# A change to a kernel

A Trainium2 kernel in Tile. Each change is traced through the code before it is run; then its result is given, and at the end why.

## The inputs

From the reference program:

~~~python
D_MODEL = 1024
BATCH = 1
SEQ = 1024
DEPTH = 1
DEC_BATCH = 8
DEC_SEQ = 16
PAST_LEN = 512
CHUNK = 64
Q_BLOCK = 128
H_G = 4
DK_G = 64
DV_G = 128
GATE_RANK = 16
GATE_TAU = 16.0
H_D = 4
DH_D = 64
DV_D = 2 * DH_D
D_FF = 2816
EPS = 1e-6
IN_SPLITS = (H_G * DK_G, H_G * DK_G, H_G * DV_G, GATE_RANK, H_G * DV_G,
             H_D * 2 * DH_D, H_D * 2 * DH_D, H_D * DV_D)
D_IN = H_G * DK_G * 2 + H_G * DV_G * 2 + GATE_RANK + H_D * 2 * DH_D * 2 + H_D * DV_D
MIX_WIDTH = H_G * DV_G + H_D * DV_D
kernel_name = "hybrid_gla_diffattn_streaming_step"
_drawn_inputs = setup_inputs
def setup_inputs(seed: int = 0) -> dict:
    key = jax.random.key(seed)
    ks = iter(jax.random.split(key, 40))
    nrm = lambda shape, scale: jax.random.normal(next(ks), shape, jnp.float32) * scale
    gain = lambda n: 1.0 + nrm((DEPTH, n), 0.05)
    return {
        "x_prompt": nrm((BATCH, SEQ, D_MODEL), 1.0),
        "x_sample": nrm((DEC_BATCH, DEC_SEQ, D_MODEL), 1.0),
        "state_gla": nrm((DEPTH, DEC_BATCH, H_G, DK_G, DV_G), 0.1),
        "cache_diff_k": nrm((DEPTH, DEC_BATCH, PAST_LEN, H_D, 2 * DH_D), 1.0),
        "cache_diff_v": nrm((DEPTH, DEC_BATCH, PAST_LEN, H_D, DV_D), 1.0),
        "w_in": nrm((DEPTH, D_MODEL, D_IN), D_MODEL ** -0.5),
        "w_gate_a2": nrm((DEPTH, GATE_RANK, H_G * DK_G), GATE_RANK ** -0.5),
        "b_gate_a": nrm((DEPTH, H_G * DK_G), 0.1),
        "gla_norm_g": gain(DV_G),
        "lambda_q1": nrm((DEPTH, DH_D), 0.1),
        "lambda_k1": nrm((DEPTH, DH_D), 0.1),
        "lambda_q2": nrm((DEPTH, DH_D), 0.1),
        "lambda_k2": nrm((DEPTH, DH_D), 0.1),
        "diff_norm_g": gain(DV_D),
        "w_out": nrm((DEPTH, MIX_WIDTH, D_MODEL), MIX_WIDTH ** -0.5),
        "mix_pre_g": gain(D_MODEL),
        "mix_post_g": gain(D_MODEL),
        "ffn1_pre_g": gain(D_MODEL),
        "ffn1_post_g": gain(D_MODEL),
        "ffn1_w_gate": nrm((DEPTH, D_MODEL, D_FF), D_MODEL ** -0.5),
        "ffn1_w_up": nrm((DEPTH, D_MODEL, D_FF), D_MODEL ** -0.5),
        "ffn1_w_down": nrm((DEPTH, D_FF, D_MODEL), D_FF ** -0.5),
        "ffn2_pre_g": gain(D_MODEL),
        "ffn2_post_g": gain(D_MODEL),
        "ffn2_w_gate": nrm((DEPTH, D_MODEL, D_FF), D_MODEL ** -0.5),
        "ffn2_w_up": nrm((DEPTH, D_MODEL, D_FF), D_MODEL ** -0.5),
        "ffn2_w_down": nrm((DEPTH, D_FF, D_MODEL), D_FF ** -0.5),
    }
def setup_inputs(seed=0):
    import zlib
    import numpy as np
    out = dict(_drawn_inputs(seed))
    spreads = {}
    factors = {}
    for name, (base, spread) in spreads.items():
        noise = np.random.default_rng([zlib.crc32(name.encode()), seed]).standard_normal(out[name].shape)
        drawn = base * np.exp(spread * noise) if base else spread * noise
        out[name] = __import__('jax').numpy.asarray(drawn.astype(out[name].dtype))
    for name, factor in factors.items():
        out[name] = (out[name] * factor).astype(out[name].dtype)
    return out
~~~

## The kernel

This version passes the check below. Parts that the changes do not touch are left out, as marked.

~~~python
from contextlib import ExitStack
import numpy as np
import concourse.bacc as _bacc
import concourse.bass as bass
import concourse.tile as tile
from concourse import bass_utils, mybir
from concourse.masks import make_identity
F32 = mybir.dt.float32
R = mybir.dt.float32r
U32 = mybir.dt.uint32
AF = mybir.ActivationFunctionType
ALU = mybir.AluOpType
AX = mybir.AxisListType
PSUM = bass.MemoryType.PSUM
D = 1024
FF = 2816
NJ = FF // 128
NT = 9
NTOK = NT * 128
SEQ = 1024
# ... lines 21 to 23 left out
EPS = 1e-6
NEG = -3e38
C_GQ, C_GK, C_GV, C_GR, C_GG, C_DQ, C_DK, C_DV = 0, 256, 512, 1024, 1040, 1552, 2064, 2576
def build(tc, nc, i, o, part="all"):
    st = ExitStack()
    pool = lambda name, bufs=1, es=st, **k: es.enter_context(
        tc.tile_pool(name=name, bufs=bufs, reuse_waits="tile", **k))
    dma = nc.sync.dma_start
    V, A, G, T = nc.vector, nc.scalar, nc.gpsimd, nc.tensor
    cst = pool("cst")
    sm = pool("sm", 4)
    gb = hp = xt = rawp = wp = pst = None
    sections = {}
    def open_mid():
        nonlocal gb, xt, rawp, wp
        e = sections["mid"] = ExitStack()
# ... lines 40 to 42 left out
        xt = pool("xt", 2, e)
    def open_right(mixer):
        nonlocal hp
        if "right" in sections:
            sections["right"].close()
        e = sections["right"] = ExitStack()
        if mixer:
            hp = e.enter_context(tc.tile_pool(name="hp", bufs=3, side="right", reuse_waits="tile"))
        else:
            return e.enter_context(tc.tile_pool(name="hf", bufs=1, side="right", reuse_waits="tile"))
    idt = cst.tile([128, 128], F32, name="idt")
    make_identity(nc, idt)
    nh = cst.tile([128, 4], F32, name="nh")
    G.memset(nh, -0.5)
    x1_d = tc.dram_tile((NTOK, D), F32, name="x1_d")
    x2_d = tc.dram_tile((NTOK, D), F32, name="x2_d")
    zt_d = tc.dram_tile((768, NTOK), F32, name="zt_d")
    pk_d = tc.dram_tile((NTOK, D), F32, name="pk_d")
    zv_d = tc.dram_tile((NTOK, 512), F32, name="zv_d")
    zg_d = tc.dram_tile((NTOK, 512), F32, name="zg_d")
    dq_d = tc.dram_tile((512, NTOK), F32, name="dq_d")
# ... lines 64 to 70 stand in the diff
    ys_o = o["y_sample"].rearrange("b s d -> (b s) d")
    rows = lambda ap, t: ap[t * 128:(t + 1) * 128, :]
    x_in = lambda t: rows(xp, t) if t < 8 else xs
    y_out = lambda t: rows(yp_o, t) if t < 8 else ys_o
    def gain(name):
        g = gb.tile([128, D], F32, name="gain")
        dma(out=g, in_=i[name].rearrange("l d -> (l d)").partition_broadcast(128))
        return g
    def rsq(ss, n, div=1.0, w=1):
        r = sm.tile([128, w], F32, name=f"r{w}")
# ... lines 81 to 92 stand in the diff
        A.copy(hi, src)
        V.tensor_tensor(out=lo, in0=src, in1=hi.bitcast(F32), op=ALU.subtract)
    def transposed(src, hi, lo, c0, nk, cols, banks=None):
        for q in range(0, nk, 4):
            pt = (banks or spare)()
            for k in range(4):
# ... lines 99 to 108 stand in the diff
    def postnorm(y, x, g, div, eng=None, junk=None):
        _, ss = sumsq(y, junk)
        r = rsq(ss, D, div)
        (eng or G).tensor_tensor(out=y, in0=y, in1=g, op=ALU.mult)
        V.scalar_tensor_tensor(out=y, in0=y, scalar=r, in1=x, op0=ALU.mult, op1=ALU.add)
    def load_x(src):
        x = xt.tile([128, D], F32, name="x")
        dma(out=x, in_=src)
        return x
    def new_h():
        return (hp.tile([128, 8, 384], R, name="hhi"), hp.tile([128, 8, 384], R, name="hlo"))
    def weight(src, p=None, eng=None):
        p = p or wp
        k, c = src.shape[1], src.shape[2]
        rw = rawp.tile([128, 1024], F32, name="rw")
        hi = p.tile([128, 1024], R, name="whi")
        lo = p.tile([128, 1024], R, name="wlo")
        v = lambda a: a[:, :k * c].rearrange("p (k c) -> p k c", k=k)
        dma(out=v(rw), in_=src)
        A.copy(hi[:, :k * c], rw[:, :k * c])
        (eng or V).tensor_tensor(out=lo[:, :k * c], in0=rw[:, :k * c], in1=hi.bitcast(F32)[:, :k * c], op=ALU.subtract)
        return v(hi), v(lo)
    def mm3(ps, a, b, first, last):
        T.matmul(ps, a[0], b[0], start=first, stop=False)
        T.matmul(ps, a[0], b[1], start=False, stop=False)
        T.matmul(ps, a[1], b[0], start=False, stop=last)
    def two(pair, *sl):
        return pair[0][sl], pair[1][sl]
    ALL = slice(None)
    tok = lambda t: slice(t * 128, t * 128 + 128)
    HT = 576
    def new_hc(p, names):
        return {a: (p.tile([128, 4, HT], R, name=a + "h"), p.tile([128, 4, HT], R, name=a + "l")) for a in names}
    def hc_part(pair, src, p, bank):
        w = 128 if p < 4 else 64
        pt = bank()
        for k in range(4):
# ... lines 146 to 159 stand in the diff
        wg, wu = kj(n + "_w_gate"), kj(n + "_w_up")
        wd = i[n + "_w_down"].rearrange("l (j p) d -> (l j) p d", p=128)
# ... lines 162 to 168 stand in the diff
            A.copy(hi, src)
            V.tensor_tensor(out=lo, in0=src, in1=hi.bitcast(F32), op=ALU.subtract)
        def wide(src):
            hi, lo = (fw.tile([128, 1024], R, name="w") for _ in range(2))
            split_w(src, hi, lo)
            return hi, lo
        def half(pair, c):
            return [x[:, c * 512:c * 512 + 512].rearrange("p (k c) -> p k c", k=4) for x in pair]
        rd = {}
        def load(j, cm):
            rg, ru = (fr.tile([128, 1024], F32, name="rw") for _ in range(2))
            for r, s in ((rg, wg), (ru, wu)):
                dma(out=r.rearrange("p (k c) -> p k c", k=8), in_=s[j])
            rd[j] = fr.tile([128, 1024], F32, name="rw")
            dma(out=rd[j], in_=wd[j])
            lo_, hi_ = slice(0, 512), slice(512, 1024)
            s12, s34 = (cm.tile([128, 1024], F32, name="cm") for _ in range(2))
            a1 = wide(rg)
            G.tensor_tensor(out=s12[:, lo_], in0=ru[:, lo_], in1=ru[:, hi_], op=ALU.add)
            G.tensor_tensor(out=s12[:, hi_], in0=s12[:, lo_], in1=rg[:, lo_], op=ALU.subtract)
            w12 = wide(s12)
            G.tensor_tensor(out=s34[:, lo_], in0=rg[:, lo_], in1=ru[:, lo_], op=ALU.subtract)
            G.tensor_tensor(out=s34[:, hi_], in0=rg[:, hi_], in1=s12[:, hi_], op=ALU.subtract)
            w34 = wide(s34)
            a22 = fw.tile([128, 1024], R, name="w")
            split_w(ru[:, hi_], a22[:, lo_], a22[:, hi_])
            W = {1: half(a1, 0), 2: half(a1, 1), 5: half(w12, 0), 6: half(w12, 1), 7: half(w34, 0), 3: half(w34, 1),
                 4: [a22[:, s].rearrange("p (k c) -> p k c", k=4) for s in (lo_, hi_)]}
            W["d"] = wide(rd[j])
            if j % 2:
                e, o_, m = rd.pop(j - 1), rd.pop(j), j // 2
                t12, t34 = (cm.tile([128, 1024], F32, name="cm") for _ in range(2))
                sub = lambda out, x, y: G.tensor_tensor(out=out, in0=x, in1=y, op=ALU.subtract)
                sub(t12[:, lo_], e[:, hi_], e[:, lo_])
                sub(t12[:, hi_], o_[:, hi_], t12[:, lo_])
                sub(t34[:, lo_], o_[:, hi_], e[:, hi_])
                sub(t34[:, hi_], o_[:, lo_], t12[:, hi_])
                for t_, pl in ((t12, slice(0, 2)), (t34, slice(2, 5, 2))):
# ... lines 207 to 212 stand in the diff
                cs = slice(s * 288, s * 288 + 288)
                for k in range(4):
                    for a, b in ((0, 0), (0, 1), (1, 0)):
                        T.matmul(ps[:, s, :288], A_[a][:, k], B_[b][:, k, cs], start=first and k == 0 and (a, b) == (0, 0),
                                 stop=k == 3 and a == 1, skip_group_check=not first)
        def gate_up(W, g, tm):
            bank = lambda: pb.tile([128, 2, 512], F32, name="b")
            buf = lambda nm: tm.tile([128, 2, 288], F32, name=nm)
            v = lambda ps: ps[:, :, :288]
            gv = lambda a: g[:, a].rearrange("p (s c) -> p s c", s=2)
            add = lambda x, ps: V.tensor_tensor(out=x, in0=x, in1=v(ps), op=ALU.add)
            X = bank()
            product(X, W[1], Hc["b11"], True)
            c11 = buf("c11")
            A.copy(c11, v(X))
            Y = bank()
            product(Y, W[2], Hc["b21"], True)
            add(c11, Y)
            A.activation(c11, c11, AF.Silu)
            product(X, W[6], Hc["t2"], False)
            c12 = buf("c12")
            A.copy(c12, v(X))
            Y = bank()
            product(Y, W[5], Hc["t1"], True)
            c22 = buf("c22")
            A.copy(c22, v(Y))
            product(X, W[7], Hc["t3"], False)
            add(c22, X)
            product(Y, W[3], Hc["b22"], False)
            add(c12, Y)
            A.activation(c12, c12, AF.Silu)
            product(X, W[4], Hc["t4"], False)
            V.tensor_tensor(out=gv(0), in0=c11, in1=v(X), op=ALU.mult)
            G.tensor_tensor(out=gv(1), in0=c12, in1=c22, op=ALU.mult)
        def sample_down(j, g, W, gs):
            hi, lo = (gs.tile([128, 2, 64], R, name=nm) for nm in ("gh", "gl"))
            split_t(hi, lo, g[:, :, 512:])
            if j == 0:
                acc.extend(pa.tile([128, 512], F32, name="pa") for _ in range(2))
            for h in range(2):
                cs = slice(h * 512, h * 512 + 512)
                for a, b in ((0, 0), (0, 1), (1, 0)):
                    T.matmul(acc[h], (hi, lo)[a].rearrange("p a c -> p (a c)"), W["d"][b][:, cs],
                             start=j == 0 and (a, b) == (0, 0), stop=j == NJ - 1 and a == 1)
        def g_sums(m, e, o_, cm):
            A1, B1, A2, B2 = e[:, 0, :512], e[:, 1, :512], o_[:, 0, :512], o_[:, 1, :512]
            s12, s34 = (cm.tile([128, 1024], F32, name="cm") for _ in range(2))
            lo_, hi_ = slice(0, 512), slice(512, 1024)
            G.tensor_tensor(out=s12[:, lo_], in0=B1, in1=B2, op=ALU.add)
            G.tensor_tensor(out=s12[:, hi_], in0=s12[:, lo_], in1=A1, op=ALU.subtract)
            G.tensor_tensor(out=s34[:, lo_], in0=A1, in1=B1, op=ALU.subtract)
            G.tensor_tensor(out=s34[:, hi_], in0=A2, in1=s12[:, hi_], op=ALU.subtract)
            for s_, pl in ((A1, place[1]), (A2, place[2]), (B2, place[4])):
# ... lines 266 to 286 stand in the diff
            gl_.append(g)
            sample_down(j, g, W, gs)
# ... lines 289 to 295 stand in the diff
        e1_close()
        if after:
            open_right(True)
        else:
            sections.pop("right").close()
# ... lines 301 to 307 stand in the diff
            A.copy(y[8][:, h * 512:h * 512 + 512], y8[h])
        gpost = gain(n + "_post_g")
        def operands(q, m, last):
            r = rawp.tile([128, 1024], F32, name="rw")
            if q > 3:
                dma(out=r, in_=gw_d[place[q], m])
            else:
                dma(out=r[:, :512], in_=gw_d[place[q], m, :, :512])
                dma(out=r[:, 512:], in_=wd[2 * m + (q > 1)][:, 512 * (q > 2):512 * (q > 2) + 512])
            hi, lo = (lw.tile([128, 1024], R, name="lw") if last else wp.tile([128, 1024], R, name=nm)
                      for nm in ("whi", "wlo"))
            split_w(r, hi, lo)
            return hi, lo
        def step(ps, q, m, ops, first, pairs=range(4)):
            hi, lo = ops
            for p in pairs:
                mms = [(x[:, tok(p)], z[:, 512:]) for x, z in ((hi, hi), (hi, lo), (lo, hi))]
                for c, (a, b) in enumerate(mms):
                    T.matmul(ps[p], a, b, start=first and m == 0 and c == 0, stop=m == NJ // 2 - 1 and c == 2,
                             skip_group_check=not first)
        def whole(ps, q, first):
            for m in range(NJ // 2):
                step(ps, q, m, operands(q, m, False), first)
        four = lambda nm: [p2.tile([128, 512], F32, name=nm) for _ in range(4)]
# ... lines 332 to 348 stand in the diff
            add(half_(p, 0), Y[p])
        whole(X, 6, False)
        for p in range(4):
            A.copy(half_(p, 1), X[p])
        Y = four("Y")
        whole(Y, 5, True)
        for p in range(4):
            A.copy(half_(p + 4, 1), Y[p])
        whole(X, 7, False)
        for p in range(4):
            add(half_(p + 4, 1), X[p])
        whole(Y, 3, False)
        for p in range(4):
            add(half_(p, 1), Y[p])
        if after:
            for m in range(NJ // 2):
# ... lines 365 to 381 stand in the diff
                ops.append(operands(4, m, True))
# ... lines 383 to 392 stand in the diff
        for m in range(n_main):
            while done < n_side and done * n_main < (m + 1) * n_side:
                next(side)
                done += 1
            next(main)
    w_in = i["w_in"].rearrange("l (k p) c -> p (l k) c", p=128)
    def load_trans(c0):
        return weight(w_in[:, :, c0:c0 + 128])
    def mm_trans(ps, W, h):
        for k in range(8):
            mm3(ps, two(W, ALL, k), two(h, ALL, k), k == 0, k == 7)
    def ev_qk(ps, s, n, b):
        if n < 2:
            A.copy(s, ps)
        else:
            A.mul(s, ps, 0.125)
        dma(out=zt_d[n * 128:n * 128 + 128, b * 384:b * 384 + 384], in_=s)
# ... lines 410 to 423 stand in the diff
        e0 = ExitStack()
        pst = pool("pst", 2, e0, space=PSUM)
        smp = pool("smp", 1, e0)
        kq = pool("kq", 1, e0)
        es = ExitStack()
        kv = pool("kv", 1, es)
        KS = [[(kv if p else kq).tile([128, 2, SEQ], R, name=f"ks{c}{p}") for c in range(2)] for p in range(2)]
        vS = [kv.tile([128, 512], F32, name=f"v{t}") for t in range(NT - 1)]
        ebl = smp.tile([128, 8, 2], F32, name="ebl")
        ebl8 = smp.tile([128, 2, NS], F32, name="ebl8")
        glag = smp.tile([128, 128], F32, name="glag")
        dma(out=glag, in_=bcast("gla_norm_g"))
        dng = smp.tile([128, 128], F32, name="dng")
        dma(out=dng, in_=bcast("diff_norm_g"))
# ... lines 438 to 440 left out
        for l, Hh in enumerate(lev):
            nb = 64 // Hh
            m = mk[:, l, :].rearrange("p (b r) -> p b r", r=Hh)
            G.affine_select(out=m, in_=m, compare_op=ALU.is_ge, fill=0.0, base=0,
                            pattern=[[-2 * Hh, nb], [0, Hh]], channel_multiplier=1)
            G.affine_select(out=m, in_=m, compare_op=ALU.is_ge, fill=0.0, base=Hh - 1,
                            pattern=[[2 * Hh, nb], [0, Hh]], channel_multiplier=-1)
        sel = kv.tile([128, 2], F32, name="sel")
        G.memset(sel, 0.0)
        XL = [kv.tile([128, 256], F32, name=f"XL{c}") for c in range(3)]
# ... lines 451 to 463 left out
        def nat(Wn, w, t, evac):
            W, step = Wn
            ps = psD.tile([128, 512], F32, name="pd")
# ... lines 467 to 469 left out
        def trans(W, b, evac):
            ps = psD.tile([128, 512], F32, name="pd")[:, :384]
            mm_trans(ps, W, H[b])
            evac(b, ps)
        def dense(units):
            ld = lambda u: load_trans(u[1]) if u[0] == "t" else load_nat(u[1], u[2])
            W = ld(units[0])
            for n, u in enumerate(units):
                Wn = ld(units[n + 1]) if n + 1 < len(units) else None
# ... lines 479 to 486 left out
                W = Wn
        def ev_gv(half):
            def f(t, ps):
                s = stg.tile([128, 384], F32, name="kt")
                A.copy(s[:, :256], ps)
                dma(out=rows(zv_d, t)[:, half * 256:half * 256 + 256], in_=s[:, :256])
# ... lines 493 to 495 left out
        def ev_dk(h):
            def f(b, ps):
                kt = stg.tile([128, 384], F32, name="kt")
                A.copy(kt, ps)
                n = 384 if b < 2 else 256
                cs = slice(b * 384, b * 384 + n)
                for c in range(2):
                    lo_p, hi_p = (slice(64, 128), slice(0, 64)) if c == 0 else (slice(0, 64), slice(64, 128))
                    K_ = KS[h // 2][c]
                    A.copy(K_[hi_p, h % 2, cs], kt[hi_p, :n])
                    V.tensor_tensor(out=K_[lo_p, h % 2, cs], in0=kt[hi_p, :n],
                                    in1=K_.bitcast(F32)[hi_p, h % 2, cs], op=ALU.subtract)
                if b == 2:
                    dma(out=sm_d[:, 0, tok(h)], in_=kt[:, 256:384])
                pt = pst.tile([128, 512], F32, name="pt")
                for q in range(3):
                    T.transpose(pt[:, tok(q)], kt[:, tok(q)], idt)
                kn = stg.tile([128, 3, 128], F32, name="kn")
                A.copy(kn, pt[:, :384].rearrange("p (q d) -> p q d", q=3))
                m = n // 128
                dma(out=nk_p[:, 3 * b:3 * b + m, h, :], in_=kn[:, :m, :])
                if b == 2:
                    dma(out=nk_s[:, h, :], in_=kn[:, 2, :])
            return f
        def ev_dq(h):
            def f(b, ps):
                qt = stg.tile([128, 384], F32, name="kt")
                A.mul(qt, ps, 0.125)
                n = 384 if b < 2 else 256
                dma(out=dq_d[h * 128:h * 128 + 128, b * 384:b * 384 + n], in_=qt[:, :n])
                if b == 2:
                    dma(out=sm_d[:, 1, tok(h)], in_=qt[:, 256:384])
# ... lines 528 to 530 left out
        def ev_dv(half):
            def f(t, ps):
                cs = slice(half * 256, half * 256 + 256)
                v = vS[t][:, cs] if t < 8 else stg.tile([128, 384], F32, name="kt")[:, :256]
                A.copy(v, ps)
                dma(out=(rows(nv_p, t) if t < 8 else nv_s)[:, cs], in_=v)
                if t == 8:
                    dma(out=sm_d[:, 2, cs], in_=v)
# ... lines 539 to 547 left out
            def f(t, ps):
                if off:
                    V.tensor_copy(grn[:, t, :], ps[:, :off])
                w = ps.shape[1] - off
                s = gt.tile([128, 272], F32, name="sg", bufs=2)
                A.activation(s[:, :w], ps[:, off:], AF.Silu)
                dma(out=rows(zg_d, t)[:, c0:c0 + w], in_=s[:, :w])
# ... lines 555 to 557 left out
        for _ in dense([("n", C_GR, 256, ev_gg(0, 16)), ("n", C_GR + 256, 272, ev_gg(240, 0))]):
            pass
        wa2 = gt.tile([16, 256], F32, name="wa2")
        dma(out=wa2, in_=i["w_gate_a2"].rearrange("l r c -> (l r) c"))
        ba = gt.tile([128, 2], F32, name="ba")
        dma(out=ba, in_=i["b_gate_a"].rearrange("l (a p) -> p (l a)", p=128))
# ... lines 564 to 568 left out
        for t in range(NT):
            pt = pst.tile([128, 512], F32, name="pt")
# ... lines 571 to 595 left out
        late = []
# ... lines 597 to 600 left out
        def gla_intra(t):
            L = TS if t == 8 else 128
            nb = 256 // L
# ... lines 604 to 606 left out
            kf, qf, bf, sp = z[:, :256], z[:, 256:512], z[:, 512:768], z[:, 768:]
# ... lines 608 to 622 left out
            for l, Hh in enumerate(lev):
# ... lines 624 to 629 left out
                X = XL[nl[0]]
# ... lines 631 to 663 left out
            def store():
                pt = pst.tile([128, 512], F32, name="pt")
# ... lines 666 to 671 left out
        lx = xt.tile([128, D], F32, name="xn")
        lam4 = lx[:, :256].rearrange("p (a d) -> p a d", a=4)
        for n, nm in enumerate(("lambda_q1", "lambda_k1", "lambda_q2", "lambda_k2")):
# ... lines 675 to 677 left out
        V.tensor_tensor(out=lt, in0=l4[:, :, 0, :], in1=l4[:, :, 1, :], op=ALU.mult)
        ls = sm.tile([128, 2, 2], F32, name="sums")[:, 0]
        V.tensor_reduce(ls, lt, axis=AX.X, op=ALU.add)
        A.activation(ls, ls, AF.Exp)
        neglam = smp.tile([128, 1], F32, name="neglam")
        V.scalar_tensor_tensor(out=neglam, in0=ls[:, 1:2], scalar=0.8 - 0.6, in1=ls[:, 0:1],
                               op0=ALU.subtract, op1=ALU.subtract)
        def attn(h, order):
# ... lines 686 to 691 left out
                qr = rawp.tile([128, 1024], F32, name="rw")[:, :256].rearrange("p (c t) -> p c t", c=2)
# ... lines 693 to 728 left out
            def flip(qi):
                w, rs = st1.pop(qi)
                wT = [ap_.tile([128, 4, 128], F32, name="wT", bufs=3) for _ in range(qi // 4 + 1)]
                for k0 in range(0, qi + 1, 4):
                    m = min(4, qi + 1 - k0)
                    pt = pst.tile([128, 512], F32, name="pt")
# ... lines 735 to 738 left out
            def values(qi):
                wT, rs = st2.pop(qi)
                pa = pst.tile([128, 512], F32, name="pt")
                for k in range(qi + 1):
                    T.matmul(pa[:, :128], wT[k // 4][:, k % 4, :], vS[k][:, tok(h)], start=k == 0, stop=k == qi)
                on = ap_.tile([128, 128], F32, name="on", bufs=2)
                V.tensor_scalar(on, pa[:, :128], rs[:, 0:1], None, op0=ALU.mult)
                ss = sm.tile([128, 1], F32, name="ss")
# ... lines 747 to 767 left out
        V.scalar_tensor_tensor(out=cf, in0=par[1], scalar=neglam, in1=par[0], op0=ALU.mult, op1=ALU.add)
        V.tensor_tensor(out=C[0], in0=C[0], in1=C[1], op=ALU.add)
# ... lines 770 to 779 left out
        def operands():
# ... lines 781 to 788 left out
            junk = f1[:, 1024:]
# ... lines 790 to 826 left out
        def gla_inter(t, mix):
# ... lines 828 to 894 left out
            ss = sm.tile([128, 4], F32, name="ss4")
# ... lines 896 to 903 left out
        def stream(s):
# ... lines 905 to 918 left out
            for h in range(4):
                pt = pst.tile([128, 512], F32, name="pt")
# ... lines 921 to 927 left out
            S = psY.tile([128, 512], F32, name="py")
# ... lines 929 to 941 left out
            A.activation(e[:, 512 + s * TS:512 + s * TS + TS], S2[:, :TS], AF.Exp, bias=mx[:, 0:1],
                         accum_out=sums[:, 1:2])
# ... lines 944 to 959 left out
        def sample_norm():
            oc = mp.tile([128, 4, 128], F32, name="oc", bufs=1)
            sq = junk
            ss = sm.tile([128, 4], F32, name="ss4")
# ... lines 964 to 970 left out
        def sample_flip(oc, mT):
            pt = pst.tile([128, 512], F32, name="pt")
            for a in range(4):
                T.transpose(pt[:, tok(a)], oc[:, a, :], idt)
            pv = pt.rearrange("p (a h r) -> p a h r", a=4, h=4)
            hi, lo, hf = (m[:, 4:8, :].rearrange("p h (a r) -> p a h r", a=4)
                          for m in (mT[0], mT[1], mT[0].bitcast(F32)))
            A.copy(hi, pv)
            V.tensor_tensor(out=lo, in0=pv, in1=hf, op=ALU.subtract)
        Wo += [weight(wo[:, k:k + 1, :], wp if k < 4 else wop) for k in range(2, 8)]
        gpost = gain("mix_post_g")
        gpre = gain(finish_gain)
# ... lines 983 to 985 left out
        def advance():
            if point[0] % 2 == 0 and streams:
                active.append(streams.pop(0))
# ... lines 989 to 992 left out
        def w_out(t, mT, last=False):
            y = mp.tile([128, D], F32, name="y")
            py = [psY.tile([128, 512], F32, name="py") for _ in range(2)] if last else []
            for a, b in [(k, hf) for k in range(8) for hf in range(2)] if last else \
                    [(k, hf) for hf in range(2) for k in range(8)]:
                if a == 0 and not last:
                    py.append(psY.tile([128, 512], F32, name="py"))
                cs = slice(b * 512, b * 512 + 512)
                mm3(py[b], two(mT, ALL, a), two(Wo[a], ALL, 0, cs), a == 0, a == 7)
                if a == 7:
                    A.copy(y[:, cs], py[b])
# ... lines 1004 to 1022 stand in the diff
        for n, t in enumerate(perm):
            mix = mp.tile([128, D], F32, name="mix", bufs=1)
            mT = mp.tile([128, 8, 128], R, name="mhi"), mp.tile([128, 8, 128], R, name="mlo")
            if t != 8:
                dma(out=mix[:, 512:], in_=rows(mix_d, t))
            gla_inter(t, mix)
            advance()
            if n == 8:
                transposed(mix, mT[0], mT[1], 0, 8, ALL, lambda: psU.tile([128, 512], F32, name="pu"))
            if prev:
                w_out(*prev)
            if oc is None and not active and not streams:
                oc = sample_norm()
            if n < 8:
                transposed(mix, mT[0], mT[1], 0, 4 if t == 8 else 8, ALL)
            if t == 8:
                sample_flip(oc, mT)
# ... lines 1040 to 1124 stand in the diff
          "gla_norm_g", "lambda_q1", "lambda_k1", "lambda_q2", "lambda_k2", "diff_norm_g", "w_out", "mix_pre_g",
          "mix_post_g", "ffn1_pre_g", "ffn1_post_g", "ffn1_w_gate", "ffn1_w_up", "ffn1_w_down", "ffn2_pre_g",
          "ffn2_post_g", "ffn2_w_gate", "ffn2_w_up", "ffn2_w_down")
OUTPUTS = {"y_prompt": (1, SEQ, D), "y_sample": (NS, TS, D), "state_p": (1, 1, 4, 64, 128),
           "new_k_p": (1, 1, SEQ, 4, 128), "new_v_p": (1, 1, SEQ, 4, 128), "state_s": (1, NS, 4, 64, 128),
           "new_k_s": (1, NS, TS, 4, 128), "new_v_s": (1, NS, TS, 4, 128)}
def kernel(**inputs):
    arrays = {n: np.ascontiguousarray(inputs[n]) for n in INPUTS}
    nc = _bacc.Bacc("TRN2", target_bir_lowering=False, num_devices=1, dynamic_dma_scratch_size=1024)
# ... lines 1134 to 1141 left out
~~~

## The check

Each version is built for the chip and then run in the instruction-level simulator with its race detector on. The run must end, and the outputs must be finite and agree with the reference within bounds. A version can fail by a data race, a semaphore race, a deadlock, NaN or inf, wrong values, a read of memory that it has not written, or a refusal by the build. The simulator fills memory that was never written with NaN and refuses most reads of bytes that still belong to an earlier tile. Tile gives a tile its slot at its first write; tiles of one tag take their slots in the order in which the code first writes them, while other ready work may be reordered; a deadlock over slots is found when the kernel is built.

## Change 1, to the kernel above

~~~diff
--- before.py
+++ after.py
@@ -64,7 +64,6 @@
     sm_d = tc.dram_tile((128, 3, 512), F32, name="sm_d")
     mix_d = tc.dram_tile((SEQ, 512), F32, name="mix_d")
     xn_d = tc.dram_tile((NTOK, D), F32, name="xn_d")
-    ts_d = tc.dram_tile((2 * 2 * 128, D), F32, name="ts_d")
     xp = i["x_prompt"].rearrange("b s d -> (b s) d")
     xs = i["x_sample"].rearrange("b s d -> (b s) d")
     yp_o = o["y_prompt"].rearrange("b s d -> (b s) d")
@@ -81,12 +80,10 @@
         V.tensor_scalar(r, ss, div * div / n, EPS * div * div, op0=ALU.mult, op1=ALU.add)
         G.tensor_tensor(out=r, in0=r, in1=nh[:, :w], op=ALU.pow)
         return r
-    def sumsq(x, xn=None, w=128):
+    def sumsq(x, xn=None):
         xn = xt.tile([128, D], F32, name="xn") if xn is None else xn
         ss = sm.tile([128, 1], F32, name="ss")
-        if w < 128:
-            V.memset(ss, 1.0)
-        A.activation(xn[:w], x, AF.Square, accum_out=ss[:w])
+        A.activation(xn, x, AF.Square, accum_out=ss)
         return xn, ss
     spare = lambda: pst.tile([128, 512], F32, name="pt")
     def split_t(hi, lo, src):
@@ -99,10 +96,10 @@
                 T.transpose(pt[:, k * 128:(k + 1) * 128], src[:, (q + k) * 128:(q + k + 1) * 128], idt)
             sl = (slice(None), slice(c0 + q, c0 + q + 4), cols)
             split_t(hi[sl], lo[sl], pt.rearrange("p (k t) -> p k t", k=4))
-    def scaled(x, g, out=None, xn=None, w=128):
-        xn, ss = sumsq(x[:w], xn, w)
+    def scaled(x, g, out=None, xn=None):
+        xn, ss = sumsq(x, xn)
         out = xn if out is None else out
-        V.scalar_tensor_tensor(out=out[:w], in0=x[:w], scalar=rsq(ss, D)[:w], in1=g[:w], op0=ALU.mult, op1=ALU.mult)
+        V.scalar_tensor_tensor(out=out, in0=x, scalar=rsq(ss, D), in1=g, op0=ALU.mult, op1=ALU.mult)
         return out
     def to_h(xn, h, tt, banks=None):
         transposed(xn, h[0], h[1], 0, 8, slice(tt * 128, tt * 128 + 128), banks)
@@ -146,14 +143,26 @@
             T.transpose(pt[:, k * w:k * w + w], src[:w, k * 128:k * 128 + 128], idt[:w, :w])
         sl = (slice(None), slice(None), slice(p * 128, p * 128 + w))
         split_t(pair[0][sl], pair[1][sl], pt[:, :4 * w].rearrange("p (k t) -> p k t", k=4))
+    def hc_tile(Hc, x, t, bank):
+        for c in range(2):
+            if t < 8:
+                hc_part(Hc[("b11", "b21", "x4", "b22")[2 * (t // 4) + c]], x[:, c * 512:c * 512 + 512], t % 4, bank)
+                continue
+            pt = bank()
+            for k in range(4):
+                T.transpose(pt[:, tok(k)], x[:, c * 512 + k * 128:c * 512 + k * 128 + 128], idt)
+            pv = pt.rearrange("p (k a t) -> p k a t", k=4, a=2)
+            for a, nm in enumerate((("b11", "x4"), ("b21", "b22"))[c]):
+                hi, lo = (z[:, :, 512:] for z in Hc[nm])
+                split_t(hi, lo, pv[:, :, a])
     def pair_sums(xa, xb, w=128):
         a1, a2, b1, b2 = (x[:w, c:c + 512] for x in (xa, xb) for c in (0, 512))
-        sub = lambda o_, x, y: G.tensor_tensor(out=o_, in0=x, in1=y, op=ALU.subtract)
-        sub(a1, b1, a1)
-        sub(b1, b2, b1)
-        sub(b2, b2, a1)
-        sub(a2, a2, b2)
-    def ffn(n, Hc, start, x_src, finish, after=None, tail=None):
+        sub = lambda e, o_, x, y: e.tensor_tensor(out=o_, in0=x, in1=y, op=ALU.subtract)
+        sub(V, a1, b1, a1)
+        sub(G, b1, b2, b1)
+        sub(V, b2, b2, a1)
+        sub(G, a2, a2, b2)
+    def ffn(n, hf, Hc, start, x_src, finish, after=None, tail=None):
         gw_d = tc.dram_tile((7, NJ // 2, 128, 1024), F32, name=n + "_gw")
         place = {5: 0, 6: 1, 7: 2, 3: 3, 4: 4, 1: 5, 2: 6}
         kj = lambda nm: i[nm].rearrange("l (k p) (j c) -> (l j) p k c", p=128, c=128)
@@ -162,7 +171,7 @@
         e1 = ExitStack()
         fr = pool("fr", 4, e1)
         fw = pool("fw", 12, e1)
-        Hc = {**Hc, **new_hc(pool("hb", 1, e1), ("t1", "t3", "t4"))}
+        Hc = {**Hc, **new_hc(pool("hb", 1, e1), ("t1", "t2", "t3"))}
         pb = pool("pb", 3, e1, space=PSUM)
         pa = pool("pa", 2, e1, space=PSUM)
         def split_w(src, hi, lo):
@@ -207,6 +216,22 @@
                     dma(out=gw_d[pl, m, :, 512:].rearrange("i p c -> p i c"),
                         in_=t_.rearrange("p (i c) -> p i c", i=2))
             return W
+        def load_plain(j):
+            rg, ru = (fr.tile([128, 1024], F32, name="rw") for _ in range(2))
+            for r, s in ((rg, wg), (ru, wu)):
+                dma(out=r.rearrange("p (k c) -> p k c", k=8), in_=s[j])
+            rd[j] = fr.tile([128, 1024], F32, name="rw")
+            dma(out=rd[j], in_=wd[j])
+            return [[half(w, 0), half(w, 1)] for w in (wide(rg), wide(ru))]
+        def plain(W, g, tm, a):
+            v = lambda ps: ps[:, :, :288]
+            gu = [pb.tile([128, 2, 512], F32, name="b") for _ in range(2)]
+            for ps, w in zip(gu, W):
+                product(ps, w[0], Hc[("b11", "x4")[a]], True)
+                product(ps, w[1], Hc[("b21", "b22")[a]], False)
+            s = tm.tile([128, 2, 288], F32, name="c11")
+            A.activation(s, v(gu[0]), AF.Silu)
+            V.tensor_tensor(out=g[:, a].rearrange("p (s c) -> p s c", s=2), in0=s, in1=v(gu[1]), op=ALU.mult)
         acc = []
         def product(ps, A_, B_, first):
             for s in range(2):
@@ -266,21 +291,46 @@
                 dma(out=gw_d[pl, m, :, :512], in_=s_)
             for s_, pl in ((s12, slice(0, 2)), (s34, slice(2, 4))):
                 dma(out=gw_d[pl, m, :, :512].rearrange("i p c -> p i c"), in_=s_.rearrange("p (i c) -> p i c", i=2))
-        nb = [0]
-        def start_bank():
-            nb[0] += 1
-            return pa.tile([128, 512], F32, name="pa")
-        es = ExitStack()
-        start(Hc, es, start_bank)
-        es.close()
         es = ExitStack()
         cm = pool("cm", 3, es)
         gp = pool("gp", 2, es)
         tm = pool("tm", 1, es)
         gs = pool("gs", 2, es)
-        W = load(0, cm)
-        gl_, late = [], None
-        for j in range(NJ):
+        row = lambda: fw.tile([128, 1024], F32, name="w")
+        bank1 = lambda: pa.tile([128, 512], F32, name="pa")
+        def bank2():
+            return pb.tile([128, 2, 512], F32, name="b")[:, 0]
+        if start:
+            start(Hc, (0, 1, 2, 8, 3), row, lambda: cm.tile([128, 1024], F32, name="cm"), bank2)
+        W = load_plain(0)
+        rd0 = rd[0]
+        g = gp.tile([128, 2, HT], F32, name="g")
+        plain(W, g, tm, 0)
+        if start:
+            start(Hc, (4, 5, 6, 7), row, None, bank1)
+        Wn = load(1, cm)
+        rest = []
+        for p in (0, 1, 4, 2, 3):
+            w = 128 if p < 4 else 64
+            xa, xb = row(), row()
+            dma(out=xa[:w], in_=rows(xn_d, p) if p < 4 else xn_d[SEQ:SEQ + 64, :])
+            dma(out=xb[:w], in_=rows(xn_d, p + 4) if p < 4 else xn_d[SEQ + 64:, :])
+            pair_sums(xa, xb, w)
+            for nm, x, c in (("t2", xb, 512), ("t1", xa, 0), ("t3", xb, 0)):
+                hc_part(Hc[nm], x[:, c:c + 512], p, bank1)
+            t4_d = rows(xn_d, p) if p < 4 else xn_d[SEQ:SEQ + 64, :]
+            dma(out=t4_d[:, 512:], in_=xa[:w, 512:])
+            rest.append((t4_d, w, p))
+        plain(W, g, tm, 1)
+        Hc["t4"] = new_hc(hf, ("x4",))["x4"]
+        for t4_d, w, p in rest:
+            x = row()
+            dma(out=x[:w, 512:], in_=t4_d[:, 512:])
+            hc_part(Hc["t4"], x[:, 512:], p, bank1)
+        sample_down(0, g, {"d": wide(rd0)}, gs)
+        gl_ = [g]
+        for j in range(1, NJ):
+            W = Wn
             Wn = load(j + 1, cm) if j + 1 < NJ else None
             g = gp.tile([128, 2, HT], F32, name="g")
             gate_up(W, g, tm)
@@ -289,7 +339,6 @@
             if j % 2:
                 g_sums(j // 2, *gl_, cm)
                 gl_ = []
-            W = Wn
         es.close()
         y8 = acc
         e1_close = e1.close
@@ -301,7 +350,9 @@
         open_mid()
         e2 = ExitStack()
         yp = pool("yp", 1, e2)
-        lw = pool("lw", 10 if after else 22, e2)
+        lw = pool("lw", 8 if after else 22, e2)
+        hs = pool("hs", 2, e2)
+        junk = yp.tile([128, D], F32, name="junk")
         p2 = pool("p2", 4, e2, space=PSUM)
         y = [yp.tile([128, D], F32, name=f"y{t}") for t in range(NT)]
         for h in range(2):
@@ -332,17 +383,36 @@
         bank = lambda: p2.tile([128, 512], F32, name="Y")
         half_ = lambda t, h: y[t][:, h * 512:h * 512 + 512]
         add = lambda o_, ps: V.tensor_tensor(out=o_, in0=o_, in1=ps, op=ALU.add)
-        def done(t, eng=G):
+        def done(t):
             x = load_x(x_src(t))
-            postnorm(y[t], x, gpost, 2.0, eng)
-            finish(t, y[t])
+            postnorm(y[t], x, gpost, 2.0, G, junk)
+            return finish(t, y[t], junk)
+        xl, s2 = {}, {}
+        def ahead(t):
+            xl[t] = load_x(x_src(t))
+            ss = yp.tile([128, 1], F32, name=f"ss{t}")
+            A.activation(junk[:, 512:], half_(t, 1), AF.Square, accum_out=ss)
+            s2[t] = ss
+            V.tensor_scalar(ss, ss, 4.0 / D, EPS * 4.0, op0=ALU.mult, op1=ALU.add)
+            G.tensor_tensor(out=half_(t, 1), in0=half_(t, 1), in1=gpost[:, 512:], op=ALU.mult)
+        def done_last(t):
+            ps = X[t - 4]
+            ss = sm.tile([128, 1], F32, name="ss")
+            A.activation(junk[:, :512], ps, AF.Square, accum_out=ss)
+            V.tensor_tensor(out=half_(t, 0), in0=ps, in1=gpost[:, :512], op=ALU.mult)
+            r = sm.tile([128, 1], F32, name="r1")
+            V.tensor_scalar(r, ss, 4.0 / D, s2[t], op0=ALU.mult, op1=ALU.add)
+            G.tensor_tensor(out=r, in0=r, in1=nh[:, :1], op=ALU.pow)
+            for h in (1, 0):
+                V.scalar_tensor_tensor(out=half_(t, h), in0=half_(t, h), scalar=r,
+                                       in1=xl[t][:, h * 512:h * 512 + 512], op0=ALU.mult, op1=ALU.add)
         X = four("X")
         whole(X, 1, True)
         for p in range(4):
             A.copy(half_(p, 0), X[p])
-        done(8)
+        xn = done(8)
         if after:
-            after(8, y[8], bank)
+            after(8, xn, bank)
         Y = four("Y")
         whole(Y, 2, True)
         for p in range(4):
@@ -365,17 +435,15 @@
                 step(X, 4, m, operands(4, m, True), False)
                 if m in (1, 4, 7, 9):
                     t = (1, 4, 7, 9).index(m)
-                    done(t)
-                    after(t, y[t], bank)
-            for p in range(4):
-                A.copy(half_(p + 4, 0), X[p])
+                    after(t, done(t), bank)
+            for t in (4, 5):
+                ahead(t)
             def one(t):
-                def f():
-                    with tc.high_priority(offset=150):
-                        done(t)
-                        after(t, y[t], bank)
-                return f
-            tail(bank, lambda: xt.tile([128, D], F32, name="xn")[:, :384], [one(t) for t in range(4, 8)])
+                done_last(t)
+                after(t, finish(t, y[t], junk), bank)
+                if t < 6:
+                    ahead(t + 2)
+            tail(bank, lambda: hs.tile([128, 384], F32, name="hs"), one)
         else:
             ops = []
             for m in range(NJ // 2):
@@ -383,10 +451,13 @@
                 if m in (1, 4, 7, 9):
                     done((1, 4, 7, 9).index(m))
             for p in range(4):
+                ahead(p + 4)
                 for m in range(NJ // 2):
                     step(X, 4, m, ops[m], False, (p,))
-                A.copy(half_(p + 4, 0), X[p])
-                done(p + 4, V if p == 3 else G)
+                done_last(p + 4)
+                for h in (1, 0):
+                    cs = slice(h * 512, h * 512 + 512)
+                    dma(out=y_out(p + 4)[:, cs], in_=y[p + 4][:, cs])
         e2.close()
     def weave(main, n_main, side, n_side):
         done = 0
@@ -410,14 +481,14 @@
     gqk = []
     def w_in_ahead():
         for c in (C_GK, C_GK + 128, C_GQ, C_GQ + 128):
-            gqk.append(load_trans(c))
+            gqk.append(weight(w_in[:, :, c:c + 128], eng=G))
     def w_in_head(b, ps_tile, st_tile, after):
         for n in range(4):
             ps = ps_tile()[:, :384]
             mm_trans(ps, gqk[n], H2[b])
+            if after:
+                after.pop(0)()
             ev_qk(ps, st_tile(), n, b)
-            for f in after[n]:
-                f()
     def mixer(H, finish_gain):
         bcast = lambda nm: i[nm].rearrange("l d -> (l d)").partition_broadcast(128)
         nonlocal pst
@@ -1004,19 +1075,11 @@
                     advance()
             postnorm(y, load_x(rows(x1_d, t)), gpost, 1.0, V if last else G, junk)
             dma(out=rows(x2_d, t), in_=y)
-            dma(out=rows(xn_d, t), in_=scaled(y, gpre))
+            xn = scaled(y, gpre)
+            dma(out=rows(xn_d, t), in_=xn)
+            return xn
         Hc = {}
-        def early_a(t):
-            x = load_x(rows(xn_d, t))
-            hc_part(Hc["b11"], x[:, :512], t, spare)
-            hc_part(Hc["b21"], x[:, 512:], t, spare)
-        def early_pair(p):
-            xa, xb = load_x(rows(xn_d, p)), load_x(rows(xn_d, p + 4))
-            hc_part(Hc["b22"], xb[:, 512:], p, spare)
-            pair_sums(xa, xb)
-            hc_part(Hc["t2"], xb[:, 512:], p, spare)
-            for q, x in enumerate((xa, xb)):
-                dma(out=rows(ts_d, 2 * p + q), in_=x)
+        early = lambda t: hc_tile(Hc, load_x(rows(xn_d, t)), t, spare)
         advance()
         prev = oc = None
         done = 0
@@ -1040,85 +1103,58 @@
             advance()
             if n == 7:
                 assert not streams and not active
-                Hc.update(new_hc(open_right(False), ("b11", "b21", "b22", "t2")))
-                early_a(0)
-                early_a(1)
-                early_pair(0)
+                hf = open_right(False)
+                Hc.update(new_hc(hf, ALL_B))
+                for a in (0, 1, 2):
+                    early(a)
             if n == 8:
-                early_a(2)
-                early_a(3)
-                early_pair(1)
+                for a in (3, 8, 4):
+                    early(a)
             prev = (t, mT)
-        w_out(*prev, last=True)
+            if n == 8:
+                early(5)
+        xn = w_out(*prev, last=True)
+        early(6)
+        hc_tile(Hc, xn, 7, spare)
         e3.close()
         e0.close()
-        return Hc
+        return hf, Hc
     perm = (0, 1, 2, 3, 4, 5, 8, 6, 7)
-    ALL_B = ("b11", "b21", "b22", "t2")
-    def start1(Hc, es, bank):
-        sp = pool("sp", 5, es)
-        so = pool("so", 1, es)
-        g = so.tile([128, D], F32, name="g")
-        junk = so.tile([128, D], F32, name="junk")
-        dma(out=g, in_=i["ffn1_pre_g"].rearrange("l d -> (l d)").partition_broadcast(128))
-        for p in range(5):
-            w = 128 if p < 4 else 64
-            xa, xb = (sp.tile([128, D], F32, name="x") for _ in range(2))
-            dma(out=xa[:w], in_=x_in(p) if p < 4 else xs[:64])
-            dma(out=xb[:w], in_=x_in(p + 4) if p < 4 else xs[64:])
-            for x in (xa, xb):
-                scaled(x, g, x, junk, w)
-            hc_part(Hc["b11"], xa[:, :512], p, bank)
-            hc_part(Hc["b21"], xa[:, 512:], p, bank)
-            hc_part(Hc["b22"], xb[:, 512:], p, bank)
-            pair_sums(xa, xb, w)
-            for nm, x, c in (("t2", xb, 512), ("t1", xa, 0), ("t3", xb, 0), ("t4", xa, 512)):
-                hc_part(Hc[nm], x[:, c:c + 512], p, bank)
-    def start2(Hc, es, bank):
-        sp = pool("sp", 7, es)
-        new = lambda: sp.tile([128, D], F32, name="x")
-        rest = []
-        for p in (4, 2, 3):
-            w = 128 if p < 4 else 64
-            xa, xb = new(), new()
-            dma(out=xa[:w], in_=rows(xn_d, p) if p < 4 else xn_d[SEQ:SEQ + 64, :])
-            dma(out=xb[:w], in_=rows(xn_d, p + 4) if p < 4 else xn_d[SEQ + 64:, :])
-            if p == 4:
-                hc_part(Hc["b11"], xa[:, :512], p, bank)
-                hc_part(Hc["b21"], xa[:, 512:], p, bank)
-            hc_part(Hc["b22"], xb[:, 512:], p, bank)
-            pair_sums(xa, xb, w)
-            hc_part(Hc["t2"], xb[:, 512:], p, bank)
-            rest.append((p, xa, xb))
-        for p in range(2):
-            xa, xb = new(), new()
-            for q, x in enumerate((xa, xb)):
-                dma(out=x, in_=rows(ts_d, 2 * p + q))
-            rest.append((p, xa, xb))
-        for p, xa, xb in rest:
-            for nm, x, c in (("t1", xa, 0), ("t3", xb, 0), ("t4", xa, 512)):
-                hc_part(Hc[nm], x[:, c:c + 512], p, bank)
+    ALL_B = ("b11", "b21", "x4", "b22")
+    pre = []
+    def start1(Hc, tiles, row, more, bank):
+        if more:
+            pre.extend(more() for _ in range(2))
+        for t in tiles:
+            x = row()
+            dma(out=x, in_=x_in(t))
+            if t == 0:
+                dma(out=pre[0], in_=i["ffn1_pre_g"].rearrange("l d -> (l d)").partition_broadcast(128))
+            scaled(x, pre[0], x, pre[1])
+            dma(out=rows(xn_d, t), in_=x)
+            hc_tile(Hc, x, t, bank)
     gm = None
     H2 = {}
-    def fin1(t, y):
+    def fin1(t, y, junk):
         nonlocal gm
         if gm is None:
             gm = gain("mix_pre_g")
         dma(out=rows(x1_d, t), in_=y)
-        scaled(y, gm, y)
-    def after1(t, y, banks):
+        xn = xt.tile([128, D], F32, name="xn")
+        return scaled(y, gm, xn, junk)
+    def after1(t, xn, banks):
         if t // 3 not in H2:
             H2[t // 3] = new_h()
-        to_h(y, H2[t // 3], t % 3, banks)
-    def tail1(bank, st, ones):
+        to_h(xn, H2[t // 3], t % 3, banks)
+    def tail1(bank, st, one):
         w_in_ahead()
-        ones[0]()
-        w_in_head(0, bank, st, [[ones[1]], [ones[2]], [], [ones[3]]])
-        w_in_head(1, bank, st, [[]] * 4)
-    ffn("ffn1", new_hc(open_right(False), ALL_B), start1, x_in, fin1, after1, tail1)
-    Hc = mixer(H2, "ffn2_pre_g")
+        w_in_head(0, bank, st, [lambda t=t: one(t) for t in range(4, 8)])
+        w_in_head(1, bank, st, [])
+    hf = open_right(False)
+    ffn("ffn1", hf, new_hc(hf, ALL_B), start1, x_in, fin1, after1, tail1)
+    hf, Hc = mixer(H2, "ffn2_pre_g")
     sections["mid"].close()
-    ffn("ffn2", Hc, start2, lambda t: rows(x2_d, t), lambda t, y: dma(out=y_out(t), in_=y))
+    ffn("ffn2", hf, Hc, None, lambda t: rows(x2_d, t), lambda t, y, junk: dma(out=y_out(t), in_=y))
     sections["mid"].close()
     st.close()
 INPUTS = ("x_prompt", "x_sample", "state_gla", "cache_diff_k", "cache_diff_v", "w_in", "w_gate_a2", "b_gate_a",
~~~

### Trace

1. Hunks in order.
- `ts_d` removed; `sumsq`, `scaled` lose `w`.
- `hc_tile` added: fills `b11,b21,x4,b22`; `pair_sums` split over V and G.
- `ffn` takes `hf`; `hb` holds `t1,t2,t3`.
- `load_plain`, `plain` added for j=0 (pools `fr`, `fw`, `pb`, `tm`).
- Start section: `row()` from `fw` tag "w", `bank1` on "pa", `bank2` on "b", `cm` tiles, `t4` bounced through `xn_d`, second `x4` allocation in `hf`.
- `lw` 10→8, `hs`, `junk`; `done`, `ahead`, `done_last`; both tails.
- `w_in_ahead` on G; `w_in_head` order; `w_out` returns `xn`; `early`; `start1`, `fin1`, `tail1`; `start2` gone.

2. Layout of `hc_tile`. `pair_sums` takes a1=xa[:512], a2=xa[512:], b1=xb[:512], b2=xb[512:], with xa tile p and xb tile p+4. Index `2*(t//4)+c`: t<4 gives b11, b21; t in 4..7 gives x4 (b1), b22 (b2). For t=8 the transposed block has 128 tokens per k; `a=2` makes 64 each; c=0 gives b11 (first 64 rows) and x4 (last 64), c=1 gives b21, b22, into columns 512:576. This equals old `xs[:64]`/`xs[64:]`. `plain(a=0)` is w[0]·b11 + w[1]·b21, `a=1` w[0]·x4 + w[1]·b22, so g[:,a] is silu(gate)·up for token half a, as in `gate_up`. In `product`, `start=first and k==0` fires per s, and each s is its own bank.

3. `pair_sums` engines. V writes a1=b1−a1; G overwrites b1 (WAR on V's read, range tracked); V writes b2 reading a1 after G read b2; G a2−b2. Same order as before, all SBUF, partition 0 start. Values unchanged.

4. PSUM in phase 1: `pb` 3×2 banks + `pa` 2 = 8, unchanged. `bank2` uses "b" before `plain`, each tile read by `split_t` at once. `gu` needs 2 of 3 slots. `bank1` tiles are all written before `acc` takes both "pa" slots in `sample_down(0,...)`, which is coded after the `t4` loop, and no `bank1` call follows.

5. `cm`, bufs=3, in ffn1. `pre[0]` (gain) and `pre[1]` (junk) hold 2 slots until the scaling of tile 7. `load(1)` then writes s12 (free slot), s34, t12, t34, each waiting on releases. Tiles 4..7 need only "w", "pa", "ss" and "r1" slots, so `pre` releases without depending on `load(1)`. s12 releases after `wide` and the subtraction that forms s34, s34 after `wide`; t12, t34 after their DMA. No cycle.

6. `fr`, bufs=4, tag "rw". `load_plain(0)`: rg0, ru0, rd0. rg0, ru0 release after `wide`. rd0 is read by `load(1)` (as `e`) and by `wide(rd0)` late. `load(1)`: rg1, ru1, rd1 with rd0 make 4. rg1, ru1, rd1 release inside `load(1)`. `load(2)` needs 3 slots beside rd0 at worst; `load(3)` runs after rd0 and needs rd2+3. Fits. `rd.pop(0)` succeeds since `load_plain` sets `rd[0]`.

7. `fw`, bufs=12, tag "w". A `load` writes a1 (2), w12 (2), w34 (2), a22 (1), d (2) = 9 tiles. Order of first writes: 5 rows (tiles 0,1,2,8,3; each released after `hc_tile` and its store), W0 4 tiles, rows 4..7, load(1) 9 tiles, pair rows, t4 rows, `wide(rd0)`, load(2).
Who releases W0? Its 4 tiles are read by `plain(W, g, tm, 0)` and `plain(W, g, tm, 1)`. The second needs x4, b22, complete after rows 4..7 and tile 8, which precede load(1) in the tag order and use the 8 free slots. So W0 can release before load(1) finishes: 4+9=13 exceeds 12 only until `plain(1)` runs. Does `plain(1)` wait on something later? Its "b" tiles follow `plain(0)`'s; "c11" in `tm` (bufs 1) follows `plain(0)`'s, released by its multiply; g is already allocated. No dependence on pair rows or their "pa" tiles. With ready work reorderable, `plain(1)` runs, W0 frees, the 9th tile of load(1) gets a slot.

8. After that, load(1) holds 9, leaving 3. Its tiles release only in `gate_up(1)`, which needs t1..t4. Pair rows take 2 at a time; xa, xb release after `hc_part` and the `t4_d` store, with one spare slot. t4 rows take 1 each. The new `x4` tiles in `hf` (bufs 1, tags x4h/x4l) wait for `plain(1)`, already done. `wide(rd0)` takes 2, released by `sample_down(0)`. load(2) then waits on `gate_up(1)`, whose inputs precede it in order: a1 of load(2) fits in 3 free slots, the rest follows releases, the same pattern as two consecutive loads in the loop. No cycle.

9. `xn_d`. ffn1: `start1` stores all nine tiles; pair loads come later in code. `t4_d[:, 512:]` overwrites the second half of rows p after xa was loaded from them; xb reads rows p+4, or SEQ+64.., disjoint. Reload reads only `[:w, 512:]`, and `hc_part` reads `src[:w]`. In ffn2 `early(0..3,8)` reads precede in code; DRAM tiles are tracked. Mixer `w_out` rewrites every row whole.

10. `early` timing, perm (0,1,2,3,4,5,8,6,7). At n=7, `w_out(*prev)` has covered 0..5 and 8; at n=8 also 6. early(0,1,2), (3,8,4), 5 are covered; early(6) after; tile 7 uses the returned `xn`. All nine tiles written. The returned `xn` is tag "xn"; early(6) uses tag "x". The lines calling the function that returns `xn` inside `w_out` are partly left out; the indentation is 12 spaces, the body level of `w_out`, so the return is at its end.

11. `done_last`. Old r = (4/D·ss + 4·EPS)^−0.5 over both halves. `ahead`: s2 = 4/D·ss1 + 4·EPS; `done_last`: 4/D·ss0 + s2. Equal. Immediate plus pointer scalar is legal; V reads one PSUM input; G touches SBUF only. Half 1 of y[4..7] is final after `add(half_(p+4,1), X[p])`. X[t−4] is final after product 4, per pair in ffn2. ACT and V reads of one bank are serialized by Tile.

12. `xt` bufs=2. ffn1, tag "x": ahead(4), ahead(5) hold both; done_last(4) frees one, ahead(6) takes it; likewise 7. ffn2: ahead/done_last alternate. Tag "xn": written by `scaled(y, gm, xn, junk)`, released by `to_h`. `gb` uses and `gqk` holding 4 `wp` pairs are as before; `operands(4, m, True)` uses `lw`, consumed per m, so 8 slots stream. ffn2 still holds 22 of 22.

13. PSUM `p2`: X 4 banks held until done_last; "Y" 4 slots. In `w_in_head`, ps is written, `one(t)` takes two more Y tiles, then `ev_qk` reads ps: 3 of 4 at most. H2[0] needs tiles 0..2, H2[1] tiles 3..5, filled before `w_in_head(1)`; H2[2] created at t=8, completed by 6, 7. ffn2 stores: 8, 0..3 by `done`, 4..7 by halves.

14. Space. Phase 1: `hf` 4 pairs and `hb` 3 pairs as before; `sp`/`so` (up to 28 KiB) vanish. Phase 2 ffn1: −8 KiB `lw`, +3 `hs`, +4 `junk`. ffn2: `hs` unused, +4 KiB `junk` plus four small tiles, with `lw` 88, y 36; `gb`, `rawp`, `wp` sizes are left out, so the total cannot be formed. Typed reuse of tag "w" (F32 rows, R weights) is equal in bytes.

15. Weighing. No fault is certain. The tightest point is "w" at 13 wanted of 12, closed by `plain(W, g, tm, 1)` depending only on tiles earlier in that tag. The riskiest access is the in-place `t4_d` store into `xn_d`, ordered after `dma(out=xa[:w], in_=rows(xn_d, p))`. Residual risks: slot deadlock at build, space in ffn2. The version should pass.

Verdict before the run: it passes the check (chance of passing: 66 in 100).

### Result

The version passed the check. It also gave the right result on a Trainium2 chip.

## Why change 1 passed

A near version deadlocked:

~~~text
DeadlockException: Deadlock detected!
Tile rw_1030 (needed by I-1032, InstDMACopy from kernel.py::190) is waiting for a slot of tag 'rw' (without tag= or offset=, a tile's tag is its name) of pool 'fr' (bufs=4); all of that tag's slots are held by rw_251, rw_793, rw_794, rw_797.
Tile w_611 (needed by I-613, InstDMACopy from kernel.py::317) is waiting for a slot of tag 'w' (without tag= or offset=, a tile's tag is its name) of pool 'fw' (bufs=12); all of that tag's slots are held by w_469, w_470, w_475, w_476, w_479, w_482, w_483, w_494, w_523, w_552, w_581, w_610.
If the tiles on a line above must be live at the same time, raise bufs= for their tag or give some of them another tag.
[cut]
~~~

From that version to this one:

~~~diff
--- before.py
+++ after.py
@@ -319,8 +319,12 @@
             for nm, x, c in (("t2", xb, 512), ("t1", xa, 0), ("t3", xb, 0)):
                 hc_part(Hc[nm], x[:, c:c + 512], p, bank1)
-            rest.append((xa, p))
+            t4_d = rows(xn_d, p) if p < 4 else xn_d[SEQ:SEQ + 64, :]
+            dma(out=t4_d[:, 512:], in_=xa[:w, 512:])
+            rest.append((t4_d, w, p))
         plain(W, g, tm, 1)
         Hc["t4"] = new_hc(hf, ("x4",))["x4"]
-        for x, p in rest:
+        for t4_d, w, p in rest:
+            x = row()
+            dma(out=x[:w, 512:], in_=t4_d[:, 512:])
             hc_part(Hc["t4"], x[:, 512:], p, bank1)
         sample_down(0, g, {"d": wide(rd0)}, gs)
~~~

The tightest place is tag "w" of `fw` (bufs=12), shared by `row()` and the weight tiles. Two rules decide: tiles of one tag are first written in code order, as the check's description says, and a slot is held until the last access of its tile.

The near version kept each `xa` for the later `hc_part(Hc["t4"], ...)`. Its `bank1` tiles follow, in tag "pa", those of all five pairs, so no `xa` could free before the fifth pair ran. The message lists twelve holders. w_494, w_523, w_552, w_581 and w_610 are the five `xa`: their numbers are 29 apart, which is one trip of the pair loop (2 rows, 2 loads, 4 subtractions and 3 times 7 in `hc_part`). The other seven are likely w12, w34, a22 and d of `load(1)`, whose last reads need finished t operands or `g`. w_611 is the fifth `xb`, since line 317 is the load `dma(out=xb[:w], ...)`, and it is the 13th tile. The "rw" wait is likely downstream: `rd0` stays held until `wide(rd0)`, whose tiles come later in "w".

Here `dma(out=t4_d[:, 512:], in_=xa[:w, 512:])` and the `t1` transposes are the last reads of `xa`, all inside its own trip. A pair needs 2 slots beside at most 9 of `load(1)`, 11 of 12. The reload `x = row()` needs one. The store cannot pass the load of the same rows, since its source `xa` depends on that load.

The trace in hindsight. Step 8 decided it: `xa`, `xb` release after `hc_part` and the `t4_d` store, two slots at a time.

Step 8 is false in "Its tiles release only in `gate_up(1)`, which needs t1..t4". `W["d"]` is read by `sample_down`, and a1 (`W[1]`, `W[2]`) needs only `b11` and `b21`, so it can free early; the message likely shows 7 held, not 9. The count of 9 remains a safe bound.

Step 10 is false where it says that lines inside `w_out` are partly left out: the kernel prints its lines 993 to 1003 and the hunk at line 1004 prints the rest, so `return xn` can be read at its end. Step 14 did rest on left-out lines: the sizes of `gb`, `rawp`, `wp`. The result settles both doubts of step 15, slot deadlock and space in ffn2.

To carry over. When staging tiles share a tag with weight tiles that stay live until those staged operands are finished, count the peak of held slots up to each tile's last read. Check also whether that last read needs a tile of another tag that is written later in code order.
